# Modulated transformer block with two attention families, cached samples and feed-forward

A Trainium2 kernel in Tile, and a series of changes to it. Each change is traced through the code, then its result is given.

The kernel normalizes nine row tiles (eight prompt tiles and one sample tile), transposes and modulates them into `hT`, projects eight units of Q, K and V, runs `Diff`, `Stick` and `Sample` attention steps, and ends with an output projection and a feed-forward part. Fp32 operands are split into a high and a low half: the scalar engine copies the high half, the vector engine or GPSIMD subtracts the low half, and matmuls add the cross products in PSUM. Tiles live in tags with fixed slot counts (`h` 6, `w` 6, `raw` 3, `qk` 10, `v` 2, `s` 11) and in four PSUM tags of two banks each. While one step applies and the next scores, `Filler` advances queued generators that project later units and compute modulation and gate rows. Tile derives the semaphores from tile accesses and gives each tag's slots out in code order.

## The inputs

The reference program's inputs, by name, type and shape:

~~~text
x_prompt: float32 [1, 1024, 1024]
x_sample: float32 [1, 64, 1024]
c_prompt: float32 [1, 1024]
c_sample: float32 [1, 1024]
cache_diff_k: float32 [1, 1, 1024, 4, 128]
cache_diff_v: float32 [1, 1, 1024, 4, 128]
cache_sb_k: float32 [1, 1, 1024, 8, 64]
cache_sb_v: float32 [1, 1, 1024, 8, 64]
w_ada: float32 [1, 1024, 6144]
b_ada: float32 [1, 6144]
g_pre_mix: float32 [1, 1024]
g_post_mix: float32 [1, 1024]
w_in: float32 [1, 1024, 3072]
lambda_q1: float32 [1, 64]
lambda_k1: float32 [1, 64]
lambda_q2: float32 [1, 64]
lambda_k2: float32 [1, 64]
diff_subln_g: float32 [1, 128]
w_out: float32 [1, 1024, 1024]
g_pre_ffn: float32 [1, 1024]
g_post_ffn: float32 [1, 1024]
w_up: float32 [1, 1024, 4096]
w_down: float32 [1, 4096, 1024]
~~~

## The kernel

This version passes the check below. Parts that the changes do not touch are left out, as marked.

~~~python
from contextlib import ExitStack
from itertools import chain
import numpy as np
import concourse.bass as bass
import concourse.tile as tile
from concourse import mybir
from concourse.masks import make_identity
F32 = mybir.dt.float32
F32R = mybir.dt.float32r
BF16 = mybir.dt.bfloat16
AF = mybir.ActivationFunctionType
ALU = mybir.AluOpType
P = 128
D = 1024
KT = D // P
TP = 1024
TS = 64
PAST = 1024
DFF = 4096
EPS = 1e-6
LAM_INIT = 0.2
BIG = 1e30
GRP = ((0, 384), (384, 384), (768, 320))
NTT = 9
def fr(ap):
    return ap.bitcast(F32)
def build(tc, I, O):
    nc = tc.nc
    ctx = ExitStack()
    sb = ctx.enter_context(tc.tile_pool(name="sb", bufs=1))
    pp = ctx.enter_context(tc.tile_pool(name="pp", bufs=2, space=bass.MemoryType.PSUM))
    dr = ctx.enter_context(tc.tile_pool(name="dr", bufs=1, space=bass.MemoryType.DRAM))
    at = tc.tile_pool(name="at", bufs=1)
    atp = at.__enter__()
    BUFS = dict(h=6, w=6, raw=3, qk=10, v=2, s=11)
    def big(name, tag, shape, dt=F32R):
        return sb.tile(shape, dt, tag=tag, name=name, bufs=BUFS[tag])
    def small(shape, name, tag, dt=F32, bufs=2):
        return sb.tile(shape, dt, tag=tag, name=name, bufs=bufs)
    def brief(shape, name, tag, dt=F32, bufs=2):
        return atp.tile(shape, dt, tag=tag, name=name, bufs=bufs)
    def bank(name, tag):
        return pp.tile([P, 512], F32, tag=tag, name=name)
    load = nc.sync.dma_start
    mm = nc.tensor.matmul
    def split(src, hi, lo, eh=None, el=None):
        (eh or nc.scalar.copy)(hi, src)
        (el or nc.vector).tensor_tensor(lo, src, fr(hi), ALU.subtract)
    def halves(name, n=2):
        return [big(f"{name}_{i}", "s", [P, 512], F32) for i in range(n)]
    ident = sb.tile([P, P], F32, name="ident")
    make_identity(nc, ident)
    mhalf = sb.tile([P, 1], F32, name="mhalf")
    nc.vector.memset(mhalf, -0.5)
    zero = brief([P, P], "zero", "od", bufs=1)
    nc.vector.memset(zero, 0.0)
    def rstd(ss, rows, name, add=EPS, inv=1.0 / D):
        r = small([P, 1], name, "rs", bufs=4)
        nc.gpsimd.tensor_scalar(r[:rows], ss, inv, add, ALU.mult, ALU.add)
        nc.gpsimd.tensor_tensor(r[:rows], r[:rows], mhalf[:rows], ALU.pow)
        return r
    def sumsq(srcs, rows, name, scratch):
        ss = small([P, 2], name, "ss", bufs=4)
        for i, (a, jk) in enumerate(zip(srcs, scratch)):
            nc.scalar.activation(jk[:rows, : a.shape[-1]], a, AF.Square, accum_out=ss[:rows, i : i + 1])
        if len(srcs) == 2:
            nc.gpsimd.tensor_tensor(ss[:rows, 0:1], ss[:rows, 0:1], ss[:rows, 1:2], ALU.add)
        return ss[:rows, 0:1]
    x_p = I["x_prompt"].rearrange("b t d -> (b t) d")
    x_s = I["x_sample"].rearrange("b t d -> (b t) d")
    def x_rows(m):
        return (x_p[m * P : (m + 1) * P, :], P) if m < 8 else (x_s, TS)
    def load_halves(tiles, src, rows):
        for i, t in enumerate(tiles):
            load(t[:rows], src[:, 512 * i : 512 * i + 512])
    def group_tiles(name):
        return [[big(f"{name}{c}{g}", "h", [P, KT, 384]) for c in "hl"] for g in range(3)]
    def load_x(m):
        src, rows = x_rows(m)
        if m < 3:
            xs = halves(f"x{m}")
            load_halves(xs, src, rows)
        else:
            x = big(f"x{m}", "qk" if m < 8 else "v", [P, 1024], F32)
            load(x[:rows], src)
            xs = [x[:, :512], x[:, 512:]]
        return xs
    xn = [load_x(m) for m in range(3)]
    cs = brief([65, P], "cs", "mx", bufs=1)
    colT = sb.tile([P, 24], F32, name="colT")
    colE = brief([P, 24], "colE", "ms", bufs=1)
    for r0, a in (
        (49, I["c_prompt"]), (57, I["c_sample"]), (24, I["g_pre_mix"]), (0, I["g_pre_ffn"]),
        (32, I["b_ada"][:, : 2 * D]), (8, I["b_ada"][:, 3 * D : 5 * D]), (48, I["diff_subln_g"]),
    ):
        load(cs[r0 : r0 + a.shape[1] // P], a.rearrange("o (k p) -> (o k) p", p=P))
    sel = sb.tile([5, 2], F32, name="sel")
    load(sel, I["sel"])
    def norm_rows(xs, rows, name):
        xn = halves("xn" + name)
        r = rstd(sumsq([x[:rows] for x in xs], rows, "ss" + name, xn), rows, "rs" + name)
        for x, y in zip(xs, xn):
            nc.scalar.activation(y[:rows], x[:rows], AF.Copy, scale=r[:rows])
        return xn
    def norm_inplace(xs, m):
        rows = x_rows(m)[1]
        jk = [small([P, 512], f"jk{m}{i}", "ah") for i in range(2)]
        r = rstd(sumsq([x[:rows] for x in xs], rows, f"ssa{m}", jk), rows, f"rsa{m}")
        for x in xs:
            nc.vector.tensor_scalar(x[:rows], x[:rows], r[:rows], None, ALU.mult)
    def rows_T(x, rows, name, tag="tr"):
        ps = bank(f"pt{name}", tag)
        for i in range(4):
            nc.tensor.transpose(ps[:, i * P : i * P + rows], x[:rows, i * P : (i + 1) * P], ident[:rows, :rows])
        return ps.rearrange("p (k c) -> p k c", k=4)[:, :, :rows]
    ps = bank("pcol", "pj")
    nc.tensor.transpose(ps[:, :65], cs, ident[:65, :65])
    cv = ps[:, 49:65].rearrange("p (j k) -> p k j", j=2)
    sc = sb.tile([P, KT, 2], F32, name="sc")
    nc.scalar.activation(sc, cv, AF.Sigmoid)
    nc.vector.tensor_tensor(sc, sc, cv, ALU.mult)
    nc.vector.tensor_copy(colT, ps[:, :24])
    nc.vector.tensor_copy(colE, ps[:, 24:48])
    gsub = sb.tile([P, 1], F32, name="gsub")
    nc.vector.tensor_scalar(gsub, ps[:, 48:49], 1.0 - LAM_INIT, None, ALU.mult)
    sc4 = sb.tile([P, KT, 4], F32R, name="sc4")
    nc.scalar.copy(sc4[:, :, 0:2], sc)
    nc.vector.tensor_tensor(sc4[:, :, 2:4], sc, fr(sc4[:, :, 0:2]), ALU.subtract)
    gD = dr.tile([2, 4, 5, 256], F32, name="gD")
    w_ada = I["w_ada"][0].rearrange("(k p) n -> p k n", p=P)
    def ada_rows(c0, n, name, early=False, late=(), exact=()):
        ps = bank("pa" + name, "pj")
        w = 1024 // n
        for q in range(KT // w):
            raw = big(f"ar{name}{q}", "qk" if early else "raw", [P, w, n], F32)
            load(raw, w_ada[:, w * q : w * q + w, c0 : c0 + n])
            if q not in exact:
                hi, lo = big(f"ah{name}{q}", "w", [P, w, n]), big(f"al{name}{q}", "w", [P, w, n])
                split(raw, hi, lo, el=nc.vector if early or q else nc.gpsimd)
            if q == 1 and late:
                late.pop()()
            for i in range(w):
                k = w * q + i
                if q in exact:
                    mm(ps[0:2, :n], lhsT=sc[:, k, :], rhs=raw[:, i, :], start=(k == 0), stop=(k == 7))
                else:
                    mm(ps[0:4, :n], lhsT=sc4[:, k, :], rhs=hi[:, i, :], start=(k == 0), stop=False)
                    mm(ps[0:4, :n], lhsT=sc4[:, k, :], rhs=lo[:, i, :], start=False, stop=(k == 7))
                yield n / (600 if q in exact else 1200)
        return ps
    def modulation(first, n, cols, name, early=False):
        A = sb.tile([P, KT, 2], F32, name="A" + name)
        B = sb.tile([P, KT, 2], F32, name="B" + name)
        w = n // P
        late = []
        def columns(ps, q, part, c0, nm):
            R = big("R" + nm, "s", [P, 512], F32) if early else brief([5, 256], "R" + nm, "R", bufs=1)
            nc.vector.tensor_copy(R[0:4, :n], ps[0:4, :n])
            ps = bank("pc" + nm, "pj")
            for i in range(w):
                mm(ps[:, 2 * i : 2 * i + 2], lhsT=R[0:4, i * P : (i + 1) * P], rhs=sel[0:4, 0:2], start=True, stop=True)
            col = lambda c: cols[:, c : c + w].unsqueeze(2).broadcast_to([P, w, 2])
            o = (B, A)[part][:, w * q : w * q + w, :]
            nc.vector.tensor_tensor(o, ps[:, 0 : 2 * w].rearrange("p (k j) -> p k j", j=2), col(8 + (c0 - first) // P), ALU.add)
            if part:
                nc.vector.scalar_tensor_tensor(o, o, 1.0, col(w * q), ALU.add, ALU.mult)
        def gen():
            for q in range(D // n):
                for part in range(2):
                    nm = f"{name}{q}{part}"
                    c0 = first + D * part + n * q
                    ps = yield from ada_rows(c0, n, nm, early, late, (3,) if early else ())
                    late.append(lambda a=(ps, q, part, c0, nm): columns(*a))
                    if not early:
                        late.pop()()
                        yield None
            if late:
                late.pop()()
        return A, B, gen()
    def gate_rows(first, name, slot, exact=()):
        for q in range(4):
            c0 = first + 256 * q
            ps = yield from ada_rows(c0, 256, f"{name}{q}", exact=exact)
            n = 2 if exact else 4
            R = brief([5, 256], f"R{name}{q}", "R", bufs=1)
            if exact:
                nc.vector.memset(R, 0.0)
            load(R[4:5, :], I["b_ada"][:, c0 : c0 + 256])
            nc.vector.tensor_copy(R[0:n], ps[0:n, :256])
            load(gD[slot, q], R)
            yield None
    def gate(gpost, name, slot, tag):
        GG = big("G" + name, tag, [P, 2, 1024], F32)
        for j, rows in ((0, P), (1, TS)):
            load(GG[:rows, j], gpost[0].partition_broadcast(rows))
        R = big(f"RG{name}", "raw", [5, 4, 256], F32)
        load(R, gD[slot].rearrange("q r c -> r q c"))
        for half in range(2):
            cols = slice(512 * half, 512 * half + 512)
            for j, rows in ((0, P), (1, TS)):
                ps = bank(f"pg{name}{half}{rows}", "pj")
                mm(ps[:rows, :], lhsT=sel[:, j : j + 1].broadcast_to([5, rows]), rhs=R[:, 2 * half : 2 * half + 2], start=True, stop=True)
                nc.vector.tensor_tensor(GG[:rows, j, cols], ps[:rows, :], GG[:rows, j, cols], ALU.mult)
        return GG
    for m in range(3):
        norm_inplace(xn[m], m)
    xp = [[rows_T(xn[m][half], P, f"a{m}{half}", ("tr", "qk", "pv")[m]) for half in range(2)] for m in range(3)]
    A1, B1, ada1 = modulation(0, 512, colE, "m1", True)
    def split_T(x, half, dst, m, rows, el=None):
        g, off = m // 3, (m % 3) * P
        ks = slice(4 * half, 4 * half + 4)
        hi, lo = (a[:, ks, off : off + rows] for a in dst[g])
        split(x[:, :, :rows], hi, lo, el=el)
        if m == 8:
            nc.vector.tensor_tensor(dst[g][0][:, ks, 320:384], x[:, :, :rows], fr(hi), ALU.subtract)
    def modulated(ps, half, m, A, B, dst, name, el=None):
        rows, j = x_rows(m)[1], int(m == 8)
        xt = (small([P, 512], f"xt{name}{half}", "al") if dst is not hT else big(f"xt{name}{half}", "s", [P, 512], F32)).rearrange("p (k c) -> p k c", k=4)
        for i in range(4):
            k = 4 * half + i
            o, a, b = xt[:, i, :rows], A[:, k, j : j + 1], B[:, k, j : j + 1]
            if i % 2 == 0:
                nc.vector.tensor_scalar(o, ps[:, i], a, b, ALU.mult, ALU.add)
            else:
                nc.scalar.activation(o, ps[:, i], AF.Identity, bias=b, scale=a)
        split_T(xt, half, dst, m, rows, el)
    def modulated_T(xn, m, A, B, dst, name, el=None):
        for half in range(2):
            modulated(rows_T(xn[half], x_rows(m)[1], f"{name}{half}"), half, m, A, B, dst, name, el)
    hT = group_tiles("h1")
    for n, m in ((19, 0), (4, 1), (4, 2)):
        for _ in range(n):
            next(ada1)
        modulated(xp[m][0], 0, m, A1, B1, hT, f"a{m}")
    for _ in ada1:
        pass
    for m in range(3):
        modulated(xp[m][1], 1, m, A1, B1, hT, f"a{m}")
    lam4 = small([P, 4, 64], "lam4", "ah")
    for i, n in enumerate(("lambda_q1", "lambda_k1", "lambda_q2", "lambda_k2")):
        load(lam4[:, i, :], I[n][0].partition_broadcast(P))
    nlam = sb.tile([P, 1], F32, name="nlam")
    lsum = sb.tile([P, 2], F32, name="lsum")
    for i in range(2):
        nc.vector.tensor_tensor(lam4[:, 2 * i, :], lam4[:, 2 * i, :], lam4[:, 2 * i + 1, :], ALU.mult)
        nc.scalar.activation(lam4[:, 2 * i + 1, :], lam4[:, 2 * i, :], AF.Copy, accum_out=lsum[:, i : i + 1])
    nc.scalar.activation(lsum, lsum, AF.Exp)
    nc.vector.tensor_tensor(nlam, lsum[:, 1:2], lsum[:, 0:1], ALU.subtract)
    nc.vector.tensor_scalar(nlam, nlam, -LAM_INIT, None, ALU.add)
    sgn = sb.tile([P, 1], F32, name="sgn")
    nc.vector.memset(sgn, 1.0)
    nc.vector.tensor_copy(sgn[64:128], nlam[64:128])
    w_in = I["w_in"][0].rearrange("(k p) n -> p k n", p=P)
    mixD = dr.tile([KT, P, TP + TS], F32, name="mixD")
    xD = dr.tile([NTT, P, D], F32, name="xD")
    smD = dr.tile([8, P, 2, TS], F32, name="smD")
    smV = dr.tile([8, TS, P], F32, name="smV")
    bd = atp.tile([P, 2, P], F32R, name="bd")
    for i in range(2):
        nc.scalar.copy(bd[:, i, :], zero)
    def weights(src, shape, name, tags=("w", "w"), el=None):
        raw = big(name + "r", "raw", shape, F32)
        hi, lo = big(name + "h", tags[0], shape), big(name + "l", tags[1], shape)
        load(raw, src)
        split(raw, hi, lo, el=el or nc.gpsimd)
        return hi, lo
    def dense_T(ps, w, act, g, per=1):
        n = GRP[g][1]
        (wh, wl), (hh, hl) = w, act[g]
        for k in range(KT):
            mm(ps[:, :n], lhsT=wh[:, k, :], rhs=hh[:, k, :n], start=(k == 0), stop=False)
            mm(ps[:, :n], lhsT=wh[:, k, :], rhs=hl[:, k, :n], start=False, stop=False)
            mm(ps[:, :n], lhsT=wl[:, k, :], rhs=hh[:, k, :n], start=False, stop=(k == 7))
            yield 3 * n / 2400
    def unit_cols(u):
        return (u * P, 512 + u * P, 1024 + u * P) if u < 4 else tuple(1536 + 512 * i + (u - 4) * P for i in range(3))
    def family(u):
        return (0, u * P) if u < 4 else (1, (u - 4) * P)
    kout, vout = (
        [O[f"{f}_{c}_{w}"].rearrange("l b t h d -> (l b t) (h d)") for w in ("prompt", "sample") for f in ("diff", "sb")]
        for c in "kv"
    )
    def natural(f, u, g, out, name):
        fam, uc = family(u)
        c0, n = GRP[g]
        nt = 3 if g < 2 else 2
        pt = bank("pn" + name, "pv")
        for i in range(nt):
            nc.tensor.transpose(pt[:, i * P : (i + 1) * P], f[:, i * P : (i + 1) * P], ident)
        if g == 2:
            nc.tensor.transpose(pt[:TS, 256:384], f[:, 256:320], ident)
        o = brief([P, 3, P], "o" + name, "vf", bufs=1)
        ptv = pt[:, :384].rearrange("p (t c) -> p t c", t=3)
        nc.vector.tensor_copy(o[:, :nt], ptv[:, :nt])
        load(out[fam][c0 : c0 + nt * P, uc : uc + P].rearrange("(t p) c -> p t c", p=P), o[:, :nt])
        if g == 2:
            nc.vector.tensor_copy(o[:TS, 2], ptv[:TS, 2])
            load(out[2 + fam][:, uc : uc + P], o[:TS, 2])
        return ptv, o
    U = [dict() for _ in range(8)]
    def proj_weights(u, i):
        c = unit_cols(u)[i]
        return weights(w_in[:, :, c : c + P], [P, KT, P], f"w{'qkv'[i]}{u}", el=nc.vector if u == 0 else None)
    def proj_q(u, g, wq):
        c0, n = GRP[g]
        qs = -0.125 if u < 4 else 0.125
        if g == 0:
            U[u]["Q"] = [big(f"Q{u}{m}", "qk", [P, TP]) for m in range(2)]
        Q = U[u]["Q"]
        ps = bank(f"pq{u}{g}", "pj")
        yield from dense_T(ps, wq, hT, g)
        w = min(n, TP - c0)
        for m in range(2):
            r, o = slice(64 * m, 64 * m + 64), slice(64 - 64 * m, 128 - 64 * m)
            nc.scalar.mul(Q[m][r, c0 : c0 + w], ps[r, :w], qs)
            nc.vector.scalar_tensor_tensor(Q[m][o, c0 : c0 + w], ps[r, :w], qs, fr(Q[m][r, c0 : c0 + w]), ALU.mult, ALU.subtract)
        if g == 2:
            qsm = brief([P, TS], f"qsm{u}", "ms", bufs=1)
            nc.scalar.mul(qsm, ps[:, 256:320], qs)
            load(smD[u, :, 0, :], qsm)
    def proj_k(u, g, wk):
        c0, n = GRP[g]
        if g == 0:
            U[u]["Kd"] = [big(f"K{u}{m}", "qk", [P, TP]) for m in range(2)]
            U[u]["Kl"] = big(f"Kl{u}", "qk", [P, TP])
        Kd, Kl = U[u]["Kd"], U[u]["Kl"]
        ps = bank(f"pk{u}{g}", "pj")
        yield from dense_T(ps, wk, hT, g)
        w = min(n, TP - c0)
        cols = slice(c0, c0 + w)
        kf = small([P, 384], f"kf{u}{g}", "kf", bufs=2)
        nc.scalar.copy(kf[:, :n], ps[:, :n])
        for m in range(2):
            r, o = slice(64 * m, 64 * m + 64), slice(64 - 64 * m, 128 - 64 * m)
            nc.scalar.copy(Kd[m][r, cols], ps[r, :w])
            nc.scalar.copy(Kd[m][o, cols], ps[r, :w])
            nc.vector.tensor_tensor(Kl[r, cols], ps[r, :w], fr(Kd[m][r, cols]), ALU.subtract)
        if g == 2:
            load(smD[u, :, 1, :], kf[:, 256:320])
        natural(kf, u, g, kout, f"k{u}{g}")
        yield 0.33
    def proj_v(u, g, wv):
        c0, n = GRP[g]
        if g == 0:
            U[u]["V"] = big(f"V{u}", "v", [P, 8, 2, P])
        V = U[u]["V"]
        ps = bank(f"pv{u}{g}", "pj")
        yield from dense_T(ps, wv, hT, g)
        vf = small([P, 384], f"vf{u}{g}", "kf", bufs=2)
        nc.scalar.copy(vf[:, :n], ps[:, :n])
        ptv, o = natural(vf, u, g, vout, f"v{u}{g}")
        if g == 2:
            load(smV[u], o[:TS, 2])
        ms = slice(3 * g, min(3 * g + 3, 8))
        src = ptv[:, : ms.stop - ms.start]
        if u < 4:
            h_, l_ = V[:, ms, 0, :], V[:, ms, 1, :]
        else:
            q4 = V.rearrange("p m a (b d) -> p m (a b) d", b=2)
            h_, l_ = q4[:, ms, 0::3, :], q4[:, ms, 1:3, :]
            src = src.rearrange("p t (a d) -> p t a d", a=2)
        split(src, h_, l_)
        yield 0.33
    PW = {}
    def proj(u, g):
        for i, f in enumerate((proj_q, proj_k, proj_v)):
            if g == 0 and (u, i) not in PW:
                PW[u, i] = proj_weights(u, i)
            for n, c in enumerate(f(u, g, PW[u, i])):
                yield c
                m = 3 * g + 3 + i
                if u == 0 and g < 2 and n in (0, 4):
                    if n == 0:
                        norm_inplace(xn[m], m)
                    else:
                        modulated_T(xn[m], m, A1, B1, hT, f"a{m}", nc.gpsimd)
                    yield 0.4
    def qk(u, m, t, c0, w, name):
        S = U[u]
        ps = bank(name, "qk")
        r, qt = slice(64 * m, 64 * m + 64), slice(P * t, P * t + P)
        mm(ps[:, :w], lhsT=S["Q"][m][:, qt], rhs=S["Kd"][m][:, c0 : c0 + w], start=True, stop=False)
        mm(ps[:, :w], lhsT=S["Q"][m][r, qt], rhs=S["Kl"][r, c0 : c0 + w], start=False, stop=True)
        return ps[:, :w]
    def chunks(W):
        return [(c, min(512, W - c)) for c in range(0, W, 512)]
    def transposed(srcs, name, kr=P):
        pt = bank("pt" + name, "tr")
        for i, a in enumerate(srcs):
            nc.tensor.transpose(pt[:kr, i * P : (i + 1) * P], a, ident)
        n = len(srcs) * P
        ah, al = (small([P, 512], f"{x}{name}", x, F32R, bufs=2) for x in ("ah", "al"))
        split(pt[:kr, :n], ah[:kr, :n], al[:kr, :n])
        return ah, al
    def apply_rows(po, parts, values):
        n = sum(len(p[0]) for p in parts)
        done = 0
        pend = []
        def times(ah, al, blocks, kr):
            nonlocal done
            for i in range(len(blocks)):
                v = values(done)
                mm(po[:, 0:256], lhsT=ah[:kr, i * P : (i + 1) * P], rhs=v.rearrange("p a d -> p (a d)"), start=(done == 0), stop=False, skip_group_check=True)
                mm(po[:, 0:P], lhsT=al[:kr, i * P : (i + 1) * P], rhs=v[:, 0, :], start=False, stop=(done == n - 1), skip_group_check=True)
                done += 1
        for blocks, kr, name, pre in parts:
            if pre:
                pre()
            pend.append((*transposed(blocks, name, kr), blocks, kr))
            yield 0.11 * len(blocks)
            if len(pend) == 2:
                times(*pend.pop(0))
                yield 0.8
        yield 0.1
        while pend:
            times(*pend.pop(0))
            yield 0.8
    tables = {}
    def exp_rows(e, mn, l, name):
        for i, a in enumerate(e):
            nc.scalar.activation(a, a, AF.Exp, bias=mn, scale=-1.0, accum_out=l[:, i : i + 1])
        for i in range(1, len(e)):
            nc.vector.tensor_tensor(l[:, 0:1], l[:, 0:1], l[:, i : i + 1], ALU.add)
    def to_mix(u, od, rows, c0, mx, dst, name):
        pt = bank(f"pm{name}", "pv")
        nc.tensor.transpose(pt[:, :rows], od[:rows], ident[:rows, :rows])
        nc.scalar.activation(mx, pt[:, :rows], AF.Copy, scale=gsub)
    mixes = {}
    class Diff:
        def __init__(self, u, t):
            self.u, self.t, self.name = u, t, f"{u}_{t}"
            self.cost = 0.33 * (t + 1) + 0.8 * (1 + t // 4) + 0.1
        def score(self):
            u, t = self.u, self.t
            if t == 0:
                tables[u] = big(f"T{u}", "raw", [P, 1024], F32)
                load(tables[u], I["dist"][u])
            T = tables[u]
            ch = chunks(P * (t + 1))
            self.e, self.l = [], []
            for m in range(2):
                s = halves(f"s{self.name}{m}", len(ch))
                e = [a[:, :w] for a, (_, w) in zip(s, ch)]
                mn = brief([P, 2], f"mn{self.name}{m}", "mn", bufs=4)
                for c, (c0, w) in enumerate(ch):
                    ps = qk(u, m, t, c0, w, f"pz{self.name}{m}{c}")
                    o = 896 - P * t + c0
# ... lines 448 to 459 left out
        def apply(self):
            u, t = self.u, self.t
            V = U[u]["V"]
# ... lines 463 to 466 left out
                def pre(e0=e0, e1=e1):
                    nc.vector.scalar_tensor_tensor(e0, e1, self.cf, e0, ALU.mult, ALU.add)
# ... lines 469 to 479 left out
        def finish(self):
            u, t = self.u, self.t
            if t % 2 == 0:
                mixes[u] = brief([P, 256], f"mx{self.name}", "mx", bufs=1)
            mx = mixes[u]
            to_mix(u, self.od, P, t * P, mx[:, (t % 2) * P : (t % 2 + 1) * P], None, self.name)
            if t % 2 == 1:
                load(mixD[u, :, (t - 1) * P : (t + 1) * P], mx)
    def stick(s, kp):
        n = len(s)
        for c in reversed(range(n)):
            w = s[c].shape[-1]
            k = kp[c][:, (1 if c == 0 else 0) : w][:, ::-1]
            nc.vector.tensor_tensor_scan(k, k, k, 1.0 if c == n - 1 else kp[c + 1][:, 0:1], ALU.mult, ALU.bypass)
            nc.vector.tensor_tensor(s[c][:, : w - 1], s[c][:, : w - 1], kp[c][:, 1:w], ALU.mult)
            if c < n - 1:
                nc.gpsimd.tensor_tensor(s[c][:, w - 1 : w], s[c][:, w - 1 : w], kp[c + 1][:, 0:1], ALU.mult)
    def earlier(s, kp, n):
        for a, f in ((s, 0.0), (kp, 1.0)):
            nc.gpsimd.affine_select(a, a, pattern=[[-1, n]], compare_op=ALU.is_gt, fill=f, base=0, channel_multiplier=1)
    class Stick:
        def __init__(self, u, q, hd):
            self.u, self.q, self.hd, self.name = u, q, hd, f"{u}_{q}{hd}"
            self.cost = 0.22 * (4 * q + 3) + 0.43 * (q + 1) + 0.1
# ... lines 504 to 517 left out
        def apply(self):
            u, q, hd = self.u, self.q, self.hd
            r, o = slice(64 * hd, 64 * hd + 64), slice(64 - 64 * hd, 128 - 64 * hd)
            V = U[u]["V"]
            po = bank(f"po{self.name}", "pv")
            pend = []
            def times(jp, ah, al):
                for i in range(2):
                    j = 2 * jp + i
                    v = V[:, j, hd, :]
                    lone = j == 2 * q + 1
                    out = po[:, P:256] if lone else po[:, 0:256]
                    cc = slice(256, 384) if lone else slice(256 * i, 256 * i + 256)
                    mm(out, lhsT=v, rhs=ah[:, cc], start=(j == 0), stop=False, skip_group_check=True)
                    mm(out, lhsT=v, rhs=al[:, cc], start=False, stop=lone, skip_group_check=True)
# ... lines 533 to 552 left out
        def finish(self):
            pass
    ck = [I[n].rearrange("l b (t p) h d -> p (l b t) (h d)", p=P) for n in ("cache_diff_k", "cache_sb_k")]
    cvv = [I[n].rearrange("l b (t p) h d -> p (l b t) (h d)", p=P) for n in ("cache_diff_v", "cache_sb_v")]
    SCH = ((0, 512), (512, 512), (1024, 64))
    class Sample:
        def __init__(self, u):
            self.u, self.name, self.cost = u, f"S{u}", 6.3
        def cache(self):
            u = self.u
            fam, uc = family(u)
            kr = big(f"ckr{u}", "raw", [P, 8, P], F32)
            load(kr, ck[fam][:, :, uc : uc + P])
            vr = big(f"cvr{u}", "raw", [P, 8, P], F32)
            load(vr, cvv[fam][:, :, uc : uc + P])
            kn = small([P, 2, TS], f"kn{u}", "kf")
            load(kn, smD[u])
            vn = small([TS, P], f"vn{u}", "kf")
            load(vn, smV[u])
            kh, kl = (big(f"ck{x}{u}", "qk", [P, PAST]) for x in "hl")
            for half in range(2):
                ps = bank(f"pck{u}{half}", "qk")
                for i in range(4):
                    nc.tensor.transpose(ps[:, i * P : (i + 1) * P], kr[:, 4 * half + i, :], ident)
                cols = slice(512 * half, 512 * half + 512)
                split(ps, kh[:, cols], kl[:, cols])
                yield 0.43
            Kn = brief([P, 2, TS], f"Kn{u}", "Kn", F32R, bufs=1)
            split(kn[:, 1, :], Kn[:, 0, :], Kn[:, 1, :])
            for m in range(2):
                r = slice(64 * m, 64 * m + 64)
                split(kn[r, 0, :], bd[r, 0, r], bd[r, 1, r])
            self.keys = [(kh[:, 0:512], kl[:, 0:512]), (kh[:, 512:], kl[:, 512:]), (Kn[:, 0, :], Kn[:, 1, :])]
            Vn = brief([TS, 2, P], f"Vn{u}", "Vn", F32R, bufs=1)
            split(vn, Vn[:, 0, :], Vn[:, 1, :])
            V = []
            for i in range(2):
                v = big(f"cv{u}{i}", "qk", [P, 4, 2, P])
                split(vr[:, 4 * i : 4 * i + 4], v[:, :, 0, :], v[:, :, 1, :], el=nc.gpsimd)
                V.append(v)
            self.V = lambda j: V[j // 4][:, j % 4] if j < 8 else Vn
        def products(self, c):
            w = SCH[c][1]
            ps = bank(f"pz{self.name}{c}", "qk")
            h_, l_ = self.keys[c]
            mm(ps[:, :w], lhsT=bd[:, 0, :], rhs=h_, start=True, stop=False)
            mm(ps[:, :w], lhsT=bd[:, 0, :], rhs=l_, start=False, stop=False)
            mm(ps[:, :w], lhsT=bd[:, 1, :], rhs=h_, start=False, stop=True)
            return ps[:, :w]
        def row(self, n):
            return halves(f"{n}{self.u}") + [brief([P, TS], f"{n}t{self.u}", "stl", bufs=2)]
        def score(self):
            u = self.u
            yield from self.cache()
            if u < 4:
                T = self.row("Ts")
# ... lines 609 to 655 left out
        def finish(self):
            u = self.u
            ms = brief([P, TS], f"ms{u}", "ms", bufs=1)
            if u < 4:
                to_mix(u, self.od, TS, TP, ms, None, self.name)
            else:
                pt = bank(f"pm{self.name}", "tr")
                nc.tensor.transpose(pt[:64, :P], self.od[:, 0:64], ident)
                nc.scalar.copy(ms[0:64], pt[0:64, 0:64])
                nc.scalar.copy(ms[64:128], pt[0:64, 64:128])
            load(mixD[u, :, TP:], ms)
    def drain(gen):
        for _ in gen:
            pass
    class Filler:
        def __init__(self):
            self.todo, self.debt = [], 0.0
        def add(self, gen, cost, name=None):
            self.todo.append([gen, cost, name])
        def left(self):
            return sum(x[1] for x in self.todo)
        def spend(self, c):
            self.debt += c
            while self.debt > 0 and self.todo:
                x = next(self.todo[0][0], None)
                if x is None:
                    self.todo.pop(0)
                else:
                    self.todo[0][1] -= x
                    self.debt -= x
            if not self.todo:
                self.debt = 0.0
        def cost_to(self, name):
            c = 0.0
            for x in self.todo:
                c += x[1]
                if x[2] == name:
                    return c
            return 0.0
        def until(self, name):
            while any(x[2] == name for x in self.todo):
                drain(self.todo.pop(0)[0])
                self.debt = 0.0
    def merge(a, b):
        a, b = iter(a), iter(b)
        while True:
            x, y = next(a, None), next(b, None)
            if x is None and y is None:
                return
            yield (x or 0.0) + (y or 0.0)
    A2, B2, mod2 = modulation(3 * D, 256, colT, "m2")
    for i in range(3):
        PW[0, i] = proj_weights(0, i)
    xn += [load_x(m) for m in range(3, NTT)]
    fill = Filler()
    sections = []
    for u in range(4):
        sections.append([Diff(u, t) for t in range(8)])
    for u in range(4, 8):
        sections.append([Stick(u, q, hd) for q in range(4) for hd in range(2)])
    for u in range(7):
        if u != 3:
            sections[u + 1].insert(1, Sample(u))
    sections[3].append(Sample(3))
    sections[7].insert(8, Sample(7))
    steps = [st for sec in sections for st in sec]
    need = []
    for u in range(8):
        sec = [st for st in sections[u] if not isinstance(st, Sample)]
        for st, g in zip((sec[0], sec[3], sec[6]) if u < 4 else (sec[0], sec[2], sec[6]), range(3)):
            need.append((steps.index(st), (u, g)))
    cost = [st.cost for st in steps]
    drain(proj(0, 0))
    rows = chain(gate_rows(2 * D, "r1", 0), mod2)
    rows2 = gate_rows(5 * D, "r2", 1, (0, 1))
    def some(rows, n):
        for c in rows:
            if c is None:
                n -= 1
                if n == 0:
                    return
            else:
                yield c
    others = {2: [(some(rows, 2), 4)],3: [(some(rows, 2), 4)],4: [(some(rows, 3), 6)],5: [(some(rows, 3), 6)],6: [(some(rows, 2), 4)],7: [(some(rows2, 4), 16)]}
    for u in range(8):
        for g in range(3):
            if u + g:
                fill.add(proj(u, g), 12, (u, g))
        for gen, c in others.get(u, ()):
            fill.add(gen, c)
    drain(steps[0].score())
    prev = None
    for j, st in enumerate(steps):
        nxt = steps[j + 1] if j + 1 < len(steps) else None
        for i, mark in need:
            if i == j + 1:
                fill.until(mark)
        ratio = max([fill.cost_to(mark) / sum(cost[j : i - 1]) for i, mark in need if i > j + 1 and sum(cost[j : i - 1]) > 0] + [0.0])
        for c in merge(st.apply(), nxt.score() if nxt is not None else ()):
            fill.spend(c * ratio)
        if prev is not None:
                prev.finish()
                prev = None
        if prev is not None:
            prev.finish()
        prev = st
    for x in fill.todo:
        drain(x[0])
    prev.finish()
    wo = []
    w_out = I["w_out"][0].rearrange("(k p) n -> p k n", p=P)
    for k in range(KT):
        wo.append(weights(w_out[:, k, :], [P, 1024], f"wo{k}", ("w", "w") if k < 3 else ("qk", "qk"), el=nc.vector))
    mT = group_tiles("m")
    for g, (c0, n) in enumerate(GRP):
        hi, lo = mT[g]
        for k in range(KT):
            st = big(f"mst{g}{k}", "s", [P, 512], F32)
            load(st[:, :n], mixD[k, :, c0 : c0 + n])
            split(st[:, :n], hi[:, k, :n], lo[:, k, :n])
            if g == 2:
                nc.vector.tensor_tensor(hi[:, k, 320:384], st[:, 256:320], fr(hi[:, k, 256:320]), ALU.subtract)
    GG1 = gate(I["g_post_mix"], "g1", 0, "v")
    h2 = [None] * 3
    pend = []
    def tail_T(m, xn):
        g = m // 3
        if h2[g] is None:
            h2[g] = [big(f"h2{c}{g}", "h", [P, KT, 384]) for c in "hl"]
        modulated_T(xn, m, A2, B2, h2, f"b{m}")
    for m in range(NTT):
        g, off = m // 3, (m % 3) * P
        hi, lo = mT[g]
        src, rows = x_rows(m)
        x = halves(f"xr{m}")
        load_halves(x, src, rows)
        pss = []
        for i in range(2):
            ps = bank(f"py{m}{i}", "qk" if i else "pv")
            cols = slice(512 * i, 512 * i + 512)
            for k in range(KT):
                wh, wl = wo[k]
                mm(ps, lhsT=hi[:, k, off : off + P], rhs=wh[:, cols], start=(k == 0), stop=False)
                mm(ps, lhsT=hi[:, k, off : off + P], rhs=wl[:, cols], start=False, stop=(m == 8 and k == 7))
                if m < 8:
# ... lines 801 to 825 left out
    ffp = ctx.enter_context(tc.tile_pool(name="ff", bufs=1))
    acc = [big(f"acc{m}", "qk", [P, 1024], F32) for m in range(NTT)]
    NB = DFF // 256
# ... lines 829 to 842 left out
    def split_weights(src, shape, name, pool, tag, bufs, el):
        raw = big(name + "r", "raw", shape, F32)
        hi, lo = (pool.tile(shape, F32R, tag=tag, name=name + x, bufs=bufs) for x in "hl")
        load(raw, src)
        split(raw, hi, lo, el=el)
        return hi, lo
    def up_weights(b, i):
        pool, tag, bufs = (sb, "w", BUFS["w"]) if i else (ffp, "w2", 2)
        return split_weights(w_up[:, :, (2 * b + i) * P : (2 * b + i + 1) * P], [P, KT, P], f"wu{b}{i}", pool, tag, bufs, nc.vector)
    def down_weights(b, i, spare=False):
        pool, tag, bufs = (ffp, "w2", 2) if spare else (sb, "w", BUFS["w"])
        return split_weights(w_dn[:, 2 * b + i, :], [P, 1024], f"wd{b}{i}", pool, tag, bufs, nc.vector if i else nc.gpsimd)
    def up(b, i, g, wu, hid):
        n = GRP[g][1]
        rh, rl = hid[g]
        ps = bank(f"pu{b}{g}{i}", "pj")
        drain(dense_T(ps, wu, h2, g))
        sq = small([P, 384], f"sq{b}{g}{i}", "kf")
        nc.scalar.activation(sq[:, :n], ps[:, :n], AF.Relu)
        nc.vector.tensor_tensor(sq[:, :n], sq[:, :n], sq[:, :n], ALU.mult)
        split(sq[:, :n], rh[i][:, :n], rl[i][:, :n])
        if g == 2:
            nc.vector.tensor_tensor(rh[i][:, 320:384], sq[:, 256:320], fr(rh[i][:, 256:320]), ALU.subtract)
# ... lines 866 to 885 left out
    def last_down(b, m, blocks, G):
# ... lines 887 to 890 left out
        load(x[:rows], xD[m, :rows, :])
        def half(i, ps):
            a = acc[m][:, 512 * i : 512 * i + 512]
            if m == 8:
                nc.scalar.copy(ps[:TS], a[64:128])
                nc.vector.tensor_tensor(a[:TS], a[:TS], ps[:TS], ALU.add)
            nc.scalar.activation(ps[:rows], a[:rows], AF.Square, accum_out=ss[:rows, i : i + 1])
            cols = slice(512 * i, 512 * i + 512)
            nc.vector.tensor_tensor(y[:rows, cols], a[:rows], G[:rows, cols], ALU.mult)
        down(b, m, blocks, half)
        def finish():
            nc.gpsimd.tensor_tensor(ss[:rows, 0:1], ss[:rows, 0:1], ss[:rows, 1:2], ALU.add)
            r = rstd(ss[:rows, 0:1], rows, f"rsf{m}")
            out = y_p[m * P : (m + 1) * P, :] if m < 8 else y_s
            for i in range(2):
                cols = slice(512 * i, 512 * i + 512)
                nc.vector.scalar_tensor_tensor(y[:rows, cols], y[:rows, cols], r[:rows], x[:rows, cols], ALU.mult, ALU.add)
                load(out[:, cols], y[:rows, cols])
# ... lines 909 to 938 left out
_INS = [
# ... lines 940 to 943 left out
_OUTS = [
# ... lines 945 to 963 left out
def kernel(**inputs):
# ... lines 965 to 970 left out
    for name, a in given.items():
        arrays[f"in_{name}"] = a
        I[name] = nc.dram_tensor(f"in_{name}", a.shape, mybir.dt.from_np(a.dtype), kind="ExternalInput").ap()
    for name, shape in _OUTS:
        O[name] = nc.dram_tensor(f"out_{name}", shape, F32, kind="ExternalOutput").ap()
# ... lines 976 to 980 left out
~~~

## The check

Each version is built for the chip and then run in the instruction-level simulator with its race detector on. The run must end, and the outputs must be finite and agree with the reference within bounds. A version can fail by a data race (a PSUM bank conflict among them), a semaphore race, a deadlock, NaN or inf, wrong values, a read of memory that it has not written, or a refusal by the build. The simulator fills memory that was never written with NaN and refuses most reads of bytes that still belong to an earlier tile. Tile gives a tile its slot at its first write; tiles of one tag take their slots in the order in which the code first writes them, while other ready work may be reordered; a deadlock over slots is found when the kernel is built.

## Change 1, to the kernel above

~~~diff
--- before.py
+++ after.py
@@ -86,6 +86,10 @@
             xs = [x[:, :512], x[:, 512:]]
         return xs
     xn = [load_x(m) for m in range(3)]
+    w_ada = I["w_ada"][0].rearrange("(k p) n -> p k n", p=P)
+    ahead = [big(f"ar0{q}", "qk", [P, 2, 512], F32) for q in range(1)]
+    for q in range(1):
+        load(ahead[q], w_ada[:, 2 * q : 2 * q + 2, 0:512])
     cs = brief([65, P], "cs", "mx", bufs=1)
     colT = sb.tile([P, 24], F32, name="colT")
     colE = brief([P, 24], "colE", "ms", bufs=1)
@@ -127,15 +131,17 @@
     nc.scalar.copy(sc4[:, :, 0:2], sc)
     nc.vector.tensor_tensor(sc4[:, :, 2:4], sc, fr(sc4[:, :, 0:2]), ALU.subtract)
     gD = dr.tile([2, 4, 5, 256], F32, name="gD")
-    w_ada = I["w_ada"][0].rearrange("(k p) n -> p k n", p=P)
     def ada_rows(c0, n, name, early=False, late=(), exact=()):
         ps = bank("pa" + name, "pj")
         w = 1024 // n
         for q in range(KT // w):
-            raw = big(f"ar{name}{q}", "qk" if early else "raw", [P, w, n], F32)
-            load(raw, w_ada[:, w * q : w * q + w, c0 : c0 + n])
+            if early and ahead:
+                raw = ahead.pop(0)
+            else:
+                raw = big(f"ar{name}{q}", "qk" if early else "raw", [P, w, n], F32)
+                load(raw, w_ada[:, w * q : w * q + w, c0 : c0 + n])
             if q not in exact:
-                hi, lo = big(f"ah{name}{q}", "w", [P, w, n]), big(f"al{name}{q}", "w", [P, w, n])
+                hi, lo = big(f"ah{name}{q}", "v" if early else "w", [P, w, n]), big(f"al{name}{q}", "raw" if early else "w", [P, w, n])
                 split(raw, hi, lo, el=nc.vector if early or q else nc.gpsimd)
             if q == 1 and late:
                 late.pop()()
@@ -169,7 +175,7 @@
                 for part in range(2):
                     nm = f"{name}{q}{part}"
                     c0 = first + D * part + n * q
-                    ps = yield from ada_rows(c0, n, nm, early, late, (3,) if early else ())
+                    ps = yield from ada_rows(c0, n, nm, early, late, (1,3,) if early else ())
                     late.append(lambda a=(ps, q, part, c0, nm): columns(*a))
                     if not early:
                         late.pop()()
~~~

The change loads the first modulation weight tile ahead of `cs`, moves the early `hi` and `lo` tiles to tags `v` and `raw`, and makes block 1 exact as well as block 3. Two things are to be checked: whether the `v`, `raw` and `qk` slots are released in the order later tiles need, and whether rows 0:4 of `ps` hold complete sums with mixed two-row and four-row matmuls.

Tag `v` has 2 slots, `raw` 3 and `qk` 10. Each of the four early `ada_rows` calls has four blocks and splits blocks 0 and 2, so a call takes two `hi` tiles in `v`, two `lo` tiles in `raw` and four blocks in `qk`. A pair's last readers are the four matmuls of its own block, written before the next split; an exact block's tile is last read by its two matmuls. One `v` and one `raw` tile are live at a time in code order. `x8` in `v` and the `wq0` loads in `raw` follow `for _ in ada1: pass`, so no slot waits on a later tile. `ahead[0]` holds k 0:2 and columns 0:512, which is block 0 of the first call.

At k = 0 the split matmul writes `ps[0:4, :n]` with `start=(k == 0)` true, so all four rows begin there. Blocks 1 and 3 add the unsplit `sc` times `raw` to rows 0:2, a whole product that needs nothing in rows 2:4. Block 2 adds to all four rows. `columns` copies complete sums.

Verdict: it passes the check.

Result: the version passed the check.

## Change 2, on top of change 1

~~~diff
--- before.py
+++ after.py
@@ -141,7 +141,7 @@
                 raw = big(f"ar{name}{q}", "qk" if early else "raw", [P, w, n], F32)
                 load(raw, w_ada[:, w * q : w * q + w, c0 : c0 + n])
             if q not in exact:
-                hi, lo = big(f"ah{name}{q}", "v" if early else "w", [P, w, n]), big(f"al{name}{q}", "raw" if early else "w", [P, w, n])
+                hi, lo = big(f"ah{name}{q}", "w", [P, w, n]), big(f"al{name}{q}", "w", [P, w, n])
                 split(raw, hi, lo, el=nc.vector if early or q else nc.gpsimd)
             if q == 1 and late:
                 late.pop()()
@@ -175,7 +175,7 @@
                 for part in range(2):
                     nm = f"{name}{q}{part}"
                     c0 = first + D * part + n * q
-                    ps = yield from ada_rows(c0, n, nm, early, late, (1,3,) if early else ())
+                    ps = yield from ada_rows(c0, n, nm, early, late, (0,2,) if early else ())
                     late.append(lambda a=(ps, q, part, c0, nm): columns(*a))
                     if not early:
                         late.pop()()
~~~

The change returns the early `hi` and `lo` tiles to tag `w` and makes blocks 0 and 2, instead of 1 and 3, the exact ones. Two things are to be checked: whether rows 2:4 of `ps` in `ada_rows` begin their accumulation from a defined state, and whether the exact matmuls of block 0 read the preloaded `ahead` tile with the matching rows of `sc`.

With n = 512, `w` is 2 and block 0 covers k = 0 and 1. It is exact, so it issues `mm(ps[0:2, :n], lhsT=sc[:, k, :], ...)`, and the only true `start=(k == 0)` of the group falls on rows 0:2. Block 1 is split: at k = 2 it issues `mm(ps[0:4, :n], lhsT=sc4[:, k, :], ...)` with start false. Nothing has written rows 2:4 of this bank's tile.

The Trainium skill, page "PSUM — Partial Sum Buffer", states that a written-bit covers a whole 32-partition quadrant per fp32 column, and that a matmul sets it also on the partitions of a written quadrant that it does not write, while leaving their data alone. Block 0 thus marks rows 2:4 as written. The matmul at k = 2 adds to them, which reads memory never written; a chip would sum stale contents.

`ahead[0]` holds k 0:2 of columns 0:512, and block 0 reads `raw[:, i, :]` with k = i, so its operands match. That fills rows 0:2 only. The first early call already reads rows 2:4 undefined.

Verdict: it reads memory that it has not written, or goes out of bounds.

Result: the version read memory that it had not written, or went out of bounds.

~~~text
RuntimeError: Attempt to read data for psum tensor pam100_185 (id: 8) accessed memory that's partially uninitialized
~~~

## Change 3, on top of change 1

~~~diff
--- before.py
+++ after.py
@@ -141,7 +141,7 @@
                 raw = big(f"ar{name}{q}", "qk" if early else "raw", [P, w, n], F32)
                 load(raw, w_ada[:, w * q : w * q + w, c0 : c0 + n])
             if q not in exact:
-                hi, lo = big(f"ah{name}{q}", "v" if early else "w", [P, w, n]), big(f"al{name}{q}", "raw" if early else "w", [P, w, n])
+                hi, lo = big(f"ah{name}{q}", "w", [P, w, n]), big(f"al{name}{q}", "w", [P, w, n])
                 split(raw, hi, lo, el=nc.vector if early or q else nc.gpsimd)
             if q == 1 and late:
                 late.pop()()
@@ -175,7 +175,7 @@
                 for part in range(2):
                     nm = f"{name}{q}{part}"
                     c0 = first + D * part + n * q
-                    ps = yield from ada_rows(c0, n, nm, early, late, (1,3,) if early else ())
+                    ps = yield from ada_rows(c0, n, nm, early, late, (0,2,) if early else ())
                     late.append(lambda a=(ps, q, part, c0, nm): columns(*a))
                     if not early:
                         late.pop()()
@@ -234,12 +234,42 @@
         for half in range(2):
             modulated(rows_T(xn[half], x_rows(m)[1], f"{name}{half}"), half, m, A, B, dst, name, el)
     hT = group_tiles("h1")
-    for n, m in ((19, 0), (4, 1), (4, 2)):
+    w_in = I["w_in"][0].rearrange("(k p) n -> p k n", p=P)
+    def weights(src, shape, name, tags=("w", "w"), el=None, early="raw"):
+        raw = big(name + "r", early, shape, F32)
+        hi, lo = big(name + "h", tags[0], shape), big(name + "l", tags[1], shape)
+        load(raw, src)
+        split(raw, hi, lo, el=el or nc.gpsimd)
+        return hi, lo
+    def dense_T(ps, w, act, g, ks=range(KT)):
+        n = GRP[g][1]
+        (wh, wl), (hh, hl) = w, act[g]
+        for k in ks:
+            mm(ps[:, :n], lhsT=wh[:, k, :], rhs=hh[:, k, :n], start=(k == 0), stop=False)
+            mm(ps[:, :n], lhsT=wh[:, k, :], rhs=hl[:, k, :n], start=False, stop=False)
+            mm(ps[:, :n], lhsT=wl[:, k, :], rhs=hh[:, k, :n], start=False, stop=(k == 7))
+            yield 3 * n / 2400
+    def unit_cols(u):
+        return (u * P, 512 + u * P, 1024 + u * P) if u < 4 else tuple(1536 + 512 * i + (u - 4) * P for i in range(3))
+    def proj_weights(u, i):
+        c = unit_cols(u)[i]
+        return weights(w_in[:, :, c : c + P], [P, KT, P], f"w{'qkv'[i]}{u}", el=nc.gpsimd if u == 0 else None, early="qk" if u == 0 else "raw")
+    PW = {}
+    for _ in range(16):
+        next(ada1)
+    for i in range(3):
+        PW[0, i] = proj_weights(0, i)
+    for n, m in ((3, 0), (4, 1), (4, 2)):
         for _ in range(n):
             next(ada1)
         modulated(xp[m][0], 0, m, A1, B1, hT, f"a{m}")
     for _ in ada1:
         pass
+    PS = {}
+    for i, tag in enumerate(("tr", "qk", "pv")):
+        PS[i] = bank(f"p0{i}", tag)
+        for _ in dense_T(PS[i], PW[0, i], hT, 0, range(4)):
+            pass
     for m in range(3):
         modulated(xp[m][1], 1, m, A1, B1, hT, f"a{m}")
     lam4 = small([P, 4, 64], "lam4", "ah")
~~~

The change returns early `hi` and `lo` to tag `w`, makes blocks 0 and 2 exact, and adds early projection weights and partial products, keeping the later definitions. Two things are to be checked: whether rows 2:4 of `ps` in `ada_rows` accumulate from a defined state, and whether the six `w` slots taken by `PW` can be freed for the rest of `ada1`.

Block 0 is exact, so the k = 0 matmul starts `ps[0:2, :n]` alone, and block 1's `mm(ps[0:4, :n], ...)` at k = 2 has start false. Rows 2:4 never start, which is a fault, but it shows only when instructions run; slots are settled earlier, in the build.

Sixteen `next(ada1)` trace two calls of eight yields. Three `proj_weights` then take all six `w` slots, whose last readers are the matmuls of `dense_T(PS[i], PW[0, i], hT, 0, range(4))`. Their `hh[:, k, :n]`, n = 384, includes the columns 256:384 of m = 2, written through that tile's `xt` in tag `s`. Before this `xt`, at the 27th `next`, block 1 of the fourth call runs `columns` for the third call, whose `R` is also in `s` and so is written first.

That `R` copies the third call's finished `ps`, which needs its block 1, whose `hi` needs a `w` slot. None of six is free: `w` waits on the partial products, they on `xt`, `xt` on `R`, `R` on `ps`, and `ps` on `w`. The build deadlocks.

Verdict: it deadlocks.

Result: the version deadlocked.

~~~text
DeadlockException: Deadlock detected!
Tile T0_704 (needed by I-705, InstDMACopy from kernel.py::473) is waiting for a slot of tag 'raw' of pool 'sb' (bufs=3); all of that tag's slots are held by wk0r_464, wq0r_458, wv0r_470.
Tile Rr11_3310 (needed by I-3311, InstDMACopy from kernel.py::194) is waiting for a slot of tag 'R' of pool 'at' (bufs=1); all of that tag's slots are held by Rr10_3254.
Tile ahm1101_274 (needed by I-276, InstTensorCopy from kernel.py::47) is waiting for a slot of tag 'w' of pool 'sb' (bufs=6); all of that tag's slots are held by wk0h_256, wk0l_257, wq0h_250, wq0l_251, wv0h_262, wv0l_263.
[cut]
~~~

## Change 4, to the kernel above

~~~diff
--- before.py
+++ after.py
@@ -765,7 +765,7 @@
     wo = []
     w_out = I["w_out"][0].rearrange("(k p) n -> p k n", p=P)
     for k in range(KT):
-        wo.append(weights(w_out[:, k, :], [P, 1024], f"wo{k}", ("w", "w") if k < 3 else ("qk", "qk"), el=nc.vector))
+        wo.append(weights(w_out[:, k, :], [P, 1024], f"wo{k}", ("w", "w") if k < 3 else ("qk", "qk")))
     mT = group_tiles("m")
     for g, (c0, n) in enumerate(GRP):
         hi, lo = mT[g]
@@ -776,6 +776,13 @@
             if g == 2:
                 nc.vector.tensor_tensor(hi[:, k, 320:384], st[:, 256:320], fr(hi[:, k, 256:320]), ALU.subtract)
     GG1 = gate(I["g_post_mix"], "g1", 0, "v")
+    def post(name, src2, rows, G, res, out):
+        jk = [small([P, 512], f"jk{i}{name}", "ah") for i in range(2)]
+        r = rstd(sumsq(src2, rows, "ss" + name, jk), rows, "rs" + name)
+        for i in range(2):
+            cols = slice(512 * i, 512 * i + 512)
+            nc.vector.scalar_tensor_tensor(out[i][:rows], src2[i], r[:rows], G[:rows, cols], ALU.mult, ALU.mult)
+            nc.vector.tensor_tensor(out[i][:rows], out[i][:rows], res[i][:rows], ALU.add)
     h2 = [None] * 3
     pend = []
     def tail_T(m, xn):
~~~

The change moves the low-half subtraction of the `wo` weights from the vector engine to GPSIMD and adds a function `post`. Two things are to be checked: whether `split` for `wo` gives GPSIMD only SBUF operands whose `raw`, `w` and `qk` slots are released in a satisfiable order, and whether defining `post` leaves the names and instructions of the tail as they were.

Without `el=nc.vector`, `weights` passes `el or nc.gpsimd` to `split`, and GPSIMD runs `tensor_tensor(lo, src, fr(hi), ALU.subtract)`. `raw`, `hi` and `lo` all come from pool `sb`, which is SBUF, and `hi` is written by `nc.scalar.copy` first. Eight raw tiles pass through three slots, each freed by its own copy and subtraction. For k < 3 three pairs fill the six `w` slots; for k = 3 to 7 five pairs fill the ten `qk` slots. The readers of `PW[7, i]`, of unit 7's `Q` and `K` tiles and of `Sample(7)`'s `qk` tiles all precede `wo = []`. After the `wo` tiles, up to the tail loop, the code takes `h`, `s`, `v`, `raw` and PSUM tiles, so no subtraction waits on a later tile. Tile orders each `lo` before the matmul that reads `wl`.

`def post(...)` executes none of its body. It binds one name; `jk`, `r`, `cols` and `i` are its own locals, and `src2`, `rows`, `G`, `res` and `out` are parameters. The tail's `rows`, `src` and `x` keep their values, and `build` already runs without that name. The tail issues the same instructions.

Verdict: it passes the check.

Result: the version passed the check.

## Change 5, on top of change 1

~~~diff
--- before.py
+++ after.py
@@ -234,12 +234,42 @@
         for half in range(2):
             modulated(rows_T(xn[half], x_rows(m)[1], f"{name}{half}"), half, m, A, B, dst, name, el)
     hT = group_tiles("h1")
-    for n, m in ((19, 0), (4, 1), (4, 2)):
+    w_in = I["w_in"][0].rearrange("(k p) n -> p k n", p=P)
+    def weights(src, shape, name, tags=("w", "w"), el=None, early="raw"):
+        raw = big(name + "r", early, shape, F32)
+        hi, lo = big(name + "h", tags[0], shape), big(name + "l", tags[1], shape)
+        load(raw, src)
+        split(raw, hi, lo, el=el or nc.gpsimd)
+        return hi, lo
+    def dense_T(ps, w, act, g, ks=range(KT)):
+        n = GRP[g][1]
+        (wh, wl), (hh, hl) = w, act[g]
+        for k in ks:
+            mm(ps[:, :n], lhsT=wh[:, k, :], rhs=hh[:, k, :n], start=(k == 0), stop=False)
+            mm(ps[:, :n], lhsT=wh[:, k, :], rhs=hl[:, k, :n], start=False, stop=False)
+            mm(ps[:, :n], lhsT=wl[:, k, :], rhs=hh[:, k, :n], start=False, stop=(k == 7))
+            yield 3 * n / 2400
+    def unit_cols(u):
+        return (u * P, 512 + u * P, 1024 + u * P) if u < 4 else tuple(1536 + 512 * i + (u - 4) * P for i in range(3))
+    def proj_weights(u, i):
+        c = unit_cols(u)[i]
+        return weights(w_in[:, :, c : c + P], [P, KT, P], f"w{'qkv'[i]}{u}", el=nc.gpsimd if u == 0 else None, early="qk" if u == 0 else "raw")
+    PW = {}
+    for _ in range(16):
+        next(ada1)
+    for i in range(3):
+        PW[0, i] = proj_weights(0, i)
+    for n, m in ((3, 0), (4, 1), (4, 2)):
         for _ in range(n):
             next(ada1)
         modulated(xp[m][0], 0, m, A1, B1, hT, f"a{m}")
     for _ in ada1:
         pass
+    PS = {}
+    for i, tag in enumerate(("tr", "qk", "pv")):
+        PS[i] = bank(f"p0{i}", tag)
+        for _ in dense_T(PS[i], PW[0, i], hT, 0, range(4)):
+            pass
     for m in range(3):
         modulated(xp[m][1], 1, m, A1, B1, hT, f"a{m}")
     lam4 = small([P, 4, 64], "lam4", "ah")
@@ -256,7 +286,6 @@
     sgn = sb.tile([P, 1], F32, name="sgn")
     nc.vector.memset(sgn, 1.0)
     nc.vector.tensor_copy(sgn[64:128], nlam[64:128])
-    w_in = I["w_in"][0].rearrange("(k p) n -> p k n", p=P)
     mixD = dr.tile([KT, P, TP + TS], F32, name="mixD")
     xD = dr.tile([NTT, P, D], F32, name="xD")
     smD = dr.tile([8, P, 2, TS], F32, name="smD")
@@ -264,22 +293,6 @@
     bd = atp.tile([P, 2, P], F32R, name="bd")
     for i in range(2):
         nc.scalar.copy(bd[:, i, :], zero)
-    def weights(src, shape, name, tags=("w", "w"), el=None):
-        raw = big(name + "r", "raw", shape, F32)
-        hi, lo = big(name + "h", tags[0], shape), big(name + "l", tags[1], shape)
-        load(raw, src)
-        split(raw, hi, lo, el=el or nc.gpsimd)
-        return hi, lo
-    def dense_T(ps, w, act, g, per=1):
-        n = GRP[g][1]
-        (wh, wl), (hh, hl) = w, act[g]
-        for k in range(KT):
-            mm(ps[:, :n], lhsT=wh[:, k, :], rhs=hh[:, k, :n], start=(k == 0), stop=False)
-            mm(ps[:, :n], lhsT=wh[:, k, :], rhs=hl[:, k, :n], start=False, stop=False)
-            mm(ps[:, :n], lhsT=wl[:, k, :], rhs=hh[:, k, :n], start=False, stop=(k == 7))
-            yield 3 * n / 2400
-    def unit_cols(u):
-        return (u * P, 512 + u * P, 1024 + u * P) if u < 4 else tuple(1536 + 512 * i + (u - 4) * P for i in range(3))
     def family(u):
         return (0, u * P) if u < 4 else (1, (u - 4) * P)
     kout, vout = (
@@ -304,17 +317,14 @@
             load(out[2 + fam][:, uc : uc + P], o[:TS, 2])
         return ptv, o
     U = [dict() for _ in range(8)]
-    def proj_weights(u, i):
-        c = unit_cols(u)[i]
-        return weights(w_in[:, :, c : c + P], [P, KT, P], f"w{'qkv'[i]}{u}", el=nc.vector if u == 0 else None)
     def proj_q(u, g, wq):
         c0, n = GRP[g]
         qs = -0.125 if u < 4 else 0.125
         if g == 0:
             U[u]["Q"] = [big(f"Q{u}{m}", "qk", [P, TP]) for m in range(2)]
         Q = U[u]["Q"]
-        ps = bank(f"pq{u}{g}", "pj")
-        yield from dense_T(ps, wq, hT, g)
+        ps, ks = (PS[0], range(4, KT)) if u + g == 0 else (bank(f"pq{u}{g}", "pj"), range(KT))
+        yield from dense_T(ps, wq, hT, g, ks)
         w = min(n, TP - c0)
         for m in range(2):
             r, o = slice(64 * m, 64 * m + 64), slice(64 - 64 * m, 128 - 64 * m)
@@ -330,8 +340,8 @@
             U[u]["Kd"] = [big(f"K{u}{m}", "qk", [P, TP]) for m in range(2)]
             U[u]["Kl"] = big(f"Kl{u}", "qk", [P, TP])
         Kd, Kl = U[u]["Kd"], U[u]["Kl"]
-        ps = bank(f"pk{u}{g}", "pj")
-        yield from dense_T(ps, wk, hT, g)
+        ps, ks = (PS[1], range(4, KT)) if u + g == 0 else (bank(f"pk{u}{g}", "pj"), range(KT))
+        yield from dense_T(ps, wk, hT, g, ks)
         w = min(n, TP - c0)
         cols = slice(c0, c0 + w)
         kf = small([P, 384], f"kf{u}{g}", "kf", bufs=2)
@@ -350,8 +360,8 @@
         if g == 0:
             U[u]["V"] = big(f"V{u}", "v", [P, 8, 2, P])
         V = U[u]["V"]
-        ps = bank(f"pv{u}{g}", "pj")
-        yield from dense_T(ps, wv, hT, g)
+        ps, ks = (PS[2], range(4, KT)) if u + g == 0 else (bank(f"pv{u}{g}", "pj"), range(KT))
+        yield from dense_T(ps, wv, hT, g, ks)
         vf = small([P, 384], f"vf{u}{g}", "kf", bufs=2)
         nc.scalar.copy(vf[:, :n], ps[:, :n])
         ptv, o = natural(vf, u, g, vout, f"v{u}{g}")
@@ -367,7 +377,6 @@
             src = src.rearrange("p t (a d) -> p t a d", a=2)
         split(src, h_, l_)
         yield 0.33
-    PW = {}
     def proj(u, g):
         for i, f in enumerate((proj_q, proj_k, proj_v)):
             if g == 0 and (u, i) not in PW:
@@ -375,7 +384,7 @@
             for n, c in enumerate(f(u, g, PW[u, i])):
                 yield c
                 m = 3 * g + 3 + i
-                if u == 0 and g < 2 and n in (0, 4):
+                if u == 0 and g < 2 and n in ((0, 3) if g == 0 else (0, 4)):
                     if n == 0:
                         norm_inplace(xn[m], m)
                     else:
@@ -710,8 +719,6 @@
                 return
             yield (x or 0.0) + (y or 0.0)
     A2, B2, mod2 = modulation(3 * D, 256, colT, "m2")
-    for i in range(3):
-        PW[0, i] = proj_weights(0, i)
     xn += [load_x(m) for m in range(3, NTT)]
     fill = Filler()
     sections = []
~~~

The change loads unit 0's projection weights during `ada1` and computes the first four contraction steps of its group 0 projections early, in banks kept in `PS`. Two things are to be checked: whether the `PS` banks can stay open in `tr`, `qk` and `pv` while other tiles of those tags are written, and whether `PW` can hold all six `w` slots while `ada1` finishes.

Each of `tr`, `qk` and `pv` has two banks, filled by `xp[0]`, `xp[1]` and `xp[2]`. The half-0 `modulated` calls read the first bank of each pair before `PS[i]` is written, and the half-1 calls free the second. In `proj_q(0, 0)` four yields come from k = 4 to 7; at n = 3 `modulated_T(xn[3], ...)` uses the second `tr` bank, one half at a time, while `PS[0]` keeps the other. `proj_k` and `proj_v` yield five times, and `natural` takes the second `pv` bank. `qk` has no further writer until `steps[0].score()`, after `drain(proj(0, 0))`. The Trainium skill, page "PSUM — Partial Sum Buffer", states that a starting matmul clears bits only in its own bank, so the open sums survive.

From the seventeenth `next(ada1)` on, the early blocks take `qk`, `v` and `raw`, `R` and `xt` take `s`, and the sums take `pj`. The raw tiles of `proj_weights(0, i)` use `qk` and are freed by their own `split`. Nothing in `ada1` asks for `w`, so three pairs hold six slots through `proj(0, 2)`.

Verdict: it passes the check.

Result: the version passed the check.

## Change 6, on top of change 5

~~~diff
--- before.py
+++ after.py
@@ -384,7 +384,7 @@
             for n, c in enumerate(f(u, g, PW[u, i])):
                 yield c
                 m = 3 * g + 3 + i
-                if u == 0 and g < 2 and n in ((0, 3) if g == 0 else (0, 4)):
+                if u == 0 and g < 2 and n in (0, 4):
                     if n == 0:
                         norm_inplace(xn[m], m)
                     else:
@@ -437,7 +437,7 @@
         for i in range(1, len(e)):
             nc.vector.tensor_tensor(l[:, 0:1], l[:, 0:1], l[:, i : i + 1], ALU.add)
     def to_mix(u, od, rows, c0, mx, dst, name):
-        pt = bank(f"pm{name}", "pv")
+        pt = bank(f"pm{name}", "tr")
         nc.tensor.transpose(pt[:, :rows], od[:rows], ident[:rows, :rows])
         nc.scalar.activation(mx, pt[:, :rows], AF.Copy, scale=gsub)
     mixes = {}
@@ -586,7 +586,7 @@
             load(vn, smV[u])
             kh, kl = (big(f"ck{x}{u}", "qk", [P, PAST]) for x in "hl")
             for half in range(2):
-                ps = bank(f"pck{u}{half}", "qk")
+                ps = bank(f"pck{u}{half}", "tr")
                 for i in range(4):
                     nc.tensor.transpose(ps[:, i * P : (i + 1) * P], kr[:, 4 * half + i, :], ident)
                 cols = slice(512 * half, 512 * half + 512)
~~~

The change tests `n in (0, 4)` for both groups in `proj` and moves the banks of `to_mix` and `Sample.cache` to tag `tr`. Two things are to be checked: whether `modulated_T` is reached for each of `xn[3]` to `xn[8]` under the yields of `proj_q`, `proj_k` and `proj_v`, and whether the two `tr` banks serve the added users without a circular wait.

In `proj_q(0, 0)` the pair is `(PS[0], range(4, KT))`, so `dense_T` yields four times, and `proj_q` has no yield of its own. `enumerate` in `proj` therefore gives n = 0 to 3. At n = 0 `norm_inplace(xn[3], 3)` runs; n = 4 never comes, so `modulated_T(xn[3], ...)` is never called. `proj_k` and `proj_v` add `yield 0.33`, reach n = 4 and serve m = 4 and 5.

For m = 3, `split_T` has g = 1 and off = 0, so columns 0:128 of `hT[1]`, named `h1h1` and `h1l1`, receive no write, while m = 4 and 5 fill 128:384. `proj(0, 1)` then starts `dense_T(ps, wq, hT, 1, ks)` with all eight k; its first matmul takes `hh[:, 0, :384]` and reads the unwritten 128 columns.

`to_mix` and `cache` each fill a `tr` bank with transposes and empty it in the following activation or `split`, before any yield. Neither keeps one bank while asking for another. The run stops on the `hT[1]` read.

Verdict: it reads memory that it has not written, or goes out of bounds.

Result: the version read memory that it had not written, or went out of bounds.

~~~text
RuntimeError: Attempt to read data for sbuf tensor h1h1_181 (id: 39) accessed memory that's partially uninitialized
~~~

## Change 7, to the kernel above

~~~diff
--- before.py
+++ after.py
@@ -146,7 +146,7 @@
                 else:
                     mm(ps[0:4, :n], lhsT=sc4[:, k, :], rhs=hi[:, i, :], start=(k == 0), stop=False)
                     mm(ps[0:4, :n], lhsT=sc4[:, k, :], rhs=lo[:, i, :], start=False, stop=(k == 7))
-                yield n / (600 if q in exact else 1200)
+                yield n / 1200
         return ps
     def modulation(first, n, cols, name, early=False):
         A = sb.tile([P, KT, 2], F32, name="A" + name)
@@ -169,11 +169,10 @@
                 for part in range(2):
                     nm = f"{name}{q}{part}"
                     c0 = first + D * part + n * q
-                    ps = yield from ada_rows(c0, n, nm, early, late, (3,) if early else ())
+                    ps = yield from ada_rows(c0, n, nm, early, late)
                     late.append(lambda a=(ps, q, part, c0, nm): columns(*a))
                     if not early:
                         late.pop()()
-                        yield None
             if late:
                 late.pop()()
         return A, B, gen()
~~~

The change makes every early modulation block split, gives all `ada_rows` yields one cost formula, and removes the `yield None` from `modulation`. Two things are to be checked: whether `some(rows, n)` still runs all of `gate_rows` and `mod2` before `A2`, `B2` and `gD` are read, and whether the six `w` slots can serve the additional `hi` and `lo` tiles of the early blocks.

`gate_rows` keeps its `yield None` after each of four rows. `some(rows, 2)` for units 2 and 3 therefore takes two rows each, and `gD` slot 0 is stored. `some(rows, 3)` for unit 4 then meets `mod2`, which gives no None; its count never reaches zero, so it runs `mod2` to the end. The entries for 5 and 6 find `rows` exhausted and yield nothing. `some(rows2, 4)` returns at the fourth None, after the fourth `load(gD[slot, q], R)`. `for x in fill.todo` drains what is left before `wo = []`, hence before `gate` loads slot 0 and `tail_T` reads `A2` and `B2`. The yielded cost enters only `Filler`'s counts, which set the pace.

Each early call now has four pairs instead of three: 4 calls x 4 blocks x 2 = 32 tiles in six `w` slots. A pair is read by its block's four matmuls, written before the next `split`, so one pair is live at a time in code order. All eight k write `ps[0:4]`, started at k = 0. The six tiles of `PW[0, i]` come after `ada1` ends.

Verdict: it passes the check.

Result: the version passed the check.
